# A change to a kernel

A Trainium2 kernel in raw Bass for eight cores. Each change is traced through the code before it is run; then its result is given, and at the end why.

## The inputs

From the reference program:

~~~python
D_MODEL = 1024
BATCH = 1
SEQ = 1024
DEPTH = 1
DEC_BATCH = 1
DEC_SEQ = 512
PAST_LEN = 128
GRID_W = 64
HEAD_DIM = 64
ATTN_HEADS = 8
ATTN_KV_HEADS = 2
ATTN_GROUP = ATTN_HEADS // ATTN_KV_HEADS
ATTN_WIDTH = ATTN_HEADS * HEAD_DIM
KV_WIDTH = ATTN_KV_HEADS * HEAD_DIM
Q_BLOCK = 128
ROPE_THETA = 10000.0
RWKV_HEADS = 8
RWKV_HEAD = 64
RWKV_WIDTH = RWKV_HEADS * RWKV_HEAD
DECAY_LORA = 64
AAA_LORA = 64
GATE_LORA = 128
N_DIR = 2
LNX_EPS = 64e-5
N_BRANCH = 2
D_FF = ((-(-8 * D_MODEL // 3) + 255) // 256) * 256
NORM_EPS = 1e-6
OFF_Q = 0
OFF_K = OFF_Q + ATTN_WIDTH
OFF_V = OFF_K + KV_WIDTH
OFF_R = OFF_V + KV_WIDTH
OFF_RK = OFF_R + RWKV_WIDTH
OFF_RV = OFF_RK + RWKV_WIDTH
OFF_WD = OFF_RV + RWKV_WIDTH
OFF_AD = OFF_WD + N_DIR * DECAY_LORA
OFF_GD = OFF_AD + N_DIR * AAA_LORA
OFF_GATE = OFF_GD + GATE_LORA
IN_COLS = OFF_GATE + N_BRANCH * D_MODEL
SHIFT_COLS = OFF_GATE - OFF_R
kernel_name = "hybrid_axial_gqa_rwkv7_bidir_encoder"
_drawn_inputs = setup_inputs
def setup_inputs(seed: int = 0) -> dict:
    key = jax.random.key(seed)
    ks = jax.random.split(key, 32)
    nrm = lambda k, shape, s: jax.random.normal(k, shape, jnp.float32) * s
    gain = lambda k, shape: 1.0 + 0.05 * jax.random.normal(k, shape, jnp.float32)
    L = DEPTH
    return {
        "x_prompt": nrm(ks[0], (BATCH, SEQ, D_MODEL), 1.0),
        "x_sample": nrm(ks[1], (DEC_BATCH, DEC_SEQ, D_MODEL), 1.0),
        "ln_mix_pre": gain(ks[2], (L, D_MODEL)),
        "ln_mix_post": gain(ks[3], (L, D_MODEL)),
        "ln_ffn_pre": gain(ks[4], (L, D_MODEL)),
        "ln_ffn_post": gain(ks[5], (L, D_MODEL)),
        "w_in": nrm(ks[6], (L, D_MODEL, IN_COLS), D_MODEL ** -0.5),
        "q_gain": gain(ks[7], (L, HEAD_DIM)),
        "k_gain": gain(ks[8], (L, HEAD_DIM)),
        "shift_mu": jax.random.uniform(ks[9], (L, SHIFT_COLS), jnp.float32),
        "w0": jax.random.uniform(ks[10], (L, N_DIR, RWKV_WIDTH), jnp.float32, -6.0, 0.0),
        "w_up": nrm(ks[11], (L, N_DIR, DECAY_LORA, RWKV_WIDTH), 0.5 * DECAY_LORA ** -0.5),
        "a0": nrm(ks[12], (L, N_DIR, RWKV_WIDTH), 0.2),
        "a_up": nrm(ks[13], (L, N_DIR, AAA_LORA, RWKV_WIDTH), 0.2 * AAA_LORA ** -0.5),
        "g_up": nrm(ks[14], (L, GATE_LORA, RWKV_WIDTH), GATE_LORA ** -0.5),
        "k_k": 0.85 + nrm(ks[15], (L, RWKV_WIDTH), 0.05),
        "k_a": gain(ks[16], (L, RWKV_WIDTH)),
        "r_k": nrm(ks[17], (L, RWKV_HEADS, RWKV_HEAD), 0.1),
        "lnx_w": gain(ks[18], (L, RWKV_WIDTH)),
        "lnx_b": nrm(ks[19], (L, RWKV_WIDTH), 0.01),
        "w_branch": nrm(ks[20], (L, N_BRANCH, ATTN_WIDTH, D_MODEL), ATTN_WIDTH ** -0.5),
        "w_out": nrm(ks[21], (L, D_MODEL, D_MODEL), D_MODEL ** -0.5),
        "w_ffn_in": nrm(ks[22], (L, D_MODEL, 2 * D_FF), D_MODEL ** -0.5),
        "w_ffn_out": nrm(ks[23], (L, D_FF, D_MODEL), D_FF ** -0.5),
    }
def setup_inputs(seed=0):
    import zlib
    import numpy as np
    out = dict(_drawn_inputs(seed))
    spreads = {}
    factors = {'q_gain': 8.0, 'k_gain': 8.0, 'w_up': 2.75, 'lnx_b': 26.205, 'k_k': 3.248, 'lnx_w': 3.169}
    for name, (base, spread) in spreads.items():
        noise = np.random.default_rng([zlib.crc32(name.encode()), seed]).standard_normal(out[name].shape)
        drawn = base * np.exp(spread * noise) if base else spread * noise
        out[name] = __import__('jax').numpy.asarray(drawn.astype(out[name].dtype))
    for name, factor in factors.items():
        out[name] = (out[name] * factor).astype(out[name].dtype)
    return out
~~~

## The kernel

This version passes the check below. Parts that the changes do not touch are left out, as marked.

~~~python
from contextlib import ExitStack
import numpy as np
import concourse.bass as bass
from concourse import mybir
F32 = mybir.dt.float32
F32R = mybir.dt.float32r
ALU = mybir.AluOpType
ACT = mybir.ActivationFunctionType
AX = mybir.AxisListType
P = 128
CORES = 8
D = 1024
KD = D // P
N_PROMPT, N_SAMPLE = 1024, 512
TB = 256
NB = N_PROMPT // TB
NPRE = NB - 1
# ... lines 18 to 23 left out
HD = 64
# ... lines 25 to 44 left out
OWN_BLOCKS = [*B_R, *B_Q, B_GD]
# ... lines 46 to 52 left out
def product(pe, out, w, x, kt, start=True, stop=True):
    for k in range(kt):
        for part, (a, b) in enumerate(((0, 0), (1, 0), (0, 1))):
            mm = pe.matmul(out, w[a](k), x[b](k), start=start and k == 0 and part == 0,
                           stop=stop and k == kt - 1 and part == 2)
    return mm
class Steps:
    def __init__(self, sem, rounds):
        self.sem, self.at, self.ends, n = sem, {}, [], 0
# ... lines 62 to 73 left out
    def done(self, ins, rnd, name):
        assert self.order[self.next] == (rnd, name), ((rnd, name), self.order[self.next])
        self.next += 1
        ins.then_inc(self.sem, 1)
# ... lines 78 to 112 left out
def preparation(a, sem, kind, const, scaled, at, uT, wd_s, ad_s, gd_s, lora_ready, stored, bonus_s=None, gt_s=None, lent=None):
# ... lines 114 to 134 left out
    PR = lent["PR"] if OWN else a.ps("PR", [P, 1024])
# ... lines 136 to 180 left out
    def act_piece(act, u, piece):
        p = u
        done = lambda ins, name: act_prep.done(ins, u, name)
# ... lines 184 to 186 left out
        one = TB if OWN else PRE
        def sigmoids(tile, base, off):
            for b in range(parts):
                ins = act.activation(tile[:, b * TB:(b + 1) * TB], PR[:, off + b * TB:off + (b + 1) * TB],
                                     ACT.Sigmoid, bias=par_of(base + b, p))
            return ins
        if piece == 0:
            if u:
                act.wait_ge(dve_prep.sem, dve_prep.value(u - 1, "before"))
# ... lines 196 to 218 left out
        if piece == 8:
            dve_did("before")
            if OWN:
                for name, tile, srcs in (("er", er_s, ((cum_s, -C), (sig_s, C))),
# ... lines 223 to 226 left out
                    for d, (src, scale) in enumerate(srcs):
                        t = slice(d * TB, (d + 1) * TB)
                        ins = act.activation(tile[:, t], src[:, t], ACT.Exp, scale=scale)
                    done(ins, name)
            else:
                done(act.activation(ea_s[:, :], sig_s[:, :], ACT.Exp, scale=-C), "ea")
                done(act.activation(eb_s[:, :], cum_s[:, :], ACT.Exp, scale=C), "eb")
            if OWN:
                for tile in (scaled.mid, scaled.end):
                    act.activation(tile[:, p, :, :], tile[:, p, :, :], ACT.Exp, scale=-C).then_inc(exps_done, 1)
            else:
                for tile in (mid_s, end_s):
                    act.activation(tile[:, p, :], tile[:, p, :], ACT.Exp, scale=-C).then_inc(exps_done, 1)
# ... lines 240 to 254 left out
    def dve_piece(dve, u, piece):
        p = u
        done = lambda ins, name: dve_prep.done(ins, u, name)
# ... lines 258 to 262 left out
        one = TB if OWN else PRE
# ... lines 264 to 281 left out
        if piece == 2:
            act_did("sig")
            for c in range(w // P):
                t = slice(c * P, (c + 1) * P)
                ins = dve.tensor_tensor_scan(cum_s[:, t], ones_s[:, :], sig_s[:, t], 0.0, ALU.mult, ALU.add)
            done(ins, "cum")
# ... lines 288 to 315 left out
            done(dve.tensor_tensor(sig_s[:, 0:w], cum_s[:, 0:w], sig_s[:, 0:w], ALU.subtract), "before")
# ... lines 317 to 345 left out
    def pe_piece(pe, u, piece):
        done = lambda ins, name: pe_prep.done(ins, u, name)
# ... lines 348 to 354 left out
        one = TB if OWN else PRE
# ... lines 356 to 399 left out
class Rope:
    def __init__(self, a, sem, const, scaled, at, bank, k_att, q_out, q_free):
        self.const, self.at, self.bank, self.q_free = const, at, bank, q_free
# ... lines 403 to 430 left out
    def act_step(self, act, what, u, *_):
# ... lines 432 to 435 left out
        if what == "root":
# ... lines 437 to 440 left out
            act.activation(self.rms[:, :], self.bank[:, 0:CB * NB * 2], ACT.Sqrt, scale=1.0 / HD, bias=self.eps[:, :])\
                .then_inc(self.roots, 1)
    def dve_step(self, dve, what, u, *g):
# ... lines 444 to 449 left out
        if what == "scale":
# ... lines 451 to 453 left out
            dve.scalar_tensor_tensor(out=self.x[u][:, t], in0=self.x[u][:, t], scalar=self.gains[:, u:u + 1], in1=self.bank[:, :],
# ... lines 455 to 459 left out
        if what == "add":
# ... lines 461 to 465 left out
            dve.tensor_tensor(self.out[u](g[0]), self.bank[:, :], self.cos[:, t], ALU.add).then_inc(self.added, 1)
    def pe_step(self, pe, what, u, *g):
        if what == "sum":
# ... lines 469 to 471 left out
            for t in range(N // P):
                mm = pe.matmul(self.bank[:, 2 * t:2 * t + 2], self.o[:, t * P:(t + 1) * P], self.const.hs[:, 0:P:HD],
                               start=True, stop=True)
            mm.then_inc(self.sums, 1)
        if what == "turn":
# ... lines 477 to 480 left out
            for i in range(0, N // self.PARTS, P):
                mm = pe.transpose(self.bank[:, i:i + P], self.o[:, t.start + i:t.start + i + P], self.const.id[:, :])
            mm.then_inc(self.turned, 1)
        if what == "swap":
# ... lines 485 to 488 left out
            pe.matmul(self.bank[:, :], self.swap, self.sin[:, self.half(g[0])], start=True, stop=True).then_inc(self.swapped, 1)
def project(nc, const, uT, scaled, wd_s, ad_s, k_att, br_s, gt_s, at):
    ctx = ExitStack()
    with ctx:
        a = Arena(nc, ctx, "pr")
        sem = lambda name: ctx.enter_context(nc.semaphore("pr_" + name))
# ... lines 495 to 521 left out
        first = lambda b: NPRE if b in OWN_BLOCKS else 0
        PRODUCTS = [(b, g) for b in range(NB_IN) for g in range(first(b), NB)]
# ... lines 524 to 529 left out
        def z_tile(b):
# ... lines 531 to 533 left out
            tile = z_s[:, b % 2, :, :] if z_of(b) is None else z_of(b).rearrange("p (g n) -> p g n", g=NB)
            return tile[:, first(b):NB, :]
# ... lines 536 to 548 left out
        CHAIN = {0: ("square",), 2: ("sum",), 3: ("root",), 4: ("spread",), 6: ("turn", 0), 7: ("scale", 0), 8: ("turn", 1),
                 9: ("scale", 1), 10: ("rotate",)}
# ... lines 551 to 569 left out
        with nc.Block() as block:
            @block.sync
            def _(sp):
# ... lines 573 to 576 left out
                def begin(b, g):
                    if g == first(b) and b + 2 < NB_IN:
                        load(b + 2)
                def end(b, g):
# ... lines 581 to 583 left out
                    if g == NB - 1 and z_of(b) is None:
                        sp.wait_ge(mixed, b + 1)
                        sp.dma_start(uT[b][:, first(b) * TB:N], z_tile(b)).then_inc(z_stored[b % 2], 16)
# ... lines 587 to 603 left out
            def _(pool):
                def end(b, g):
                    if g == NB - 1:
                        u = u_s[b % 2][:, first(b):NB, :]
# ... lines 608 to 610 left out
                        pool.tensor_tensor(t_s[:, first(b):NB, :], u[:, :, 0:TB], u[:, :, 2:HALO], ALU.add).then_inc(neighbours, 1)
# ... lines 612 to 620 left out
            def _(act):
# ... lines 622 to 626 left out
                def begin(b, g):
                    if g == first(b) and b + 1 < NB_IN:
                        split(b + 1)
                def end(b, g):
# ... lines 631 to 633 left out
                    if z_of(b) is None and any(i < b and i % 2 == b % 2 for i in STORED):
                        wait_stored(act, b - 2)
                    act.activation(z_tile(b), u_s[b % 2][:, first(b):NB, 1:TB + 1], ACT.Copy, scale=mu1[:, b:b + 1])\
# ... lines 637 to 641 left out
                for g in range(NB):
                    for i in range(QUARTERS):
                        act.wait_ge(x_in[i], 16 * (g + 1))
                        for k in range(i * QK, (i + 1) * QK):
                            act.activation(h_hi[:, k, g, :], x_s[:, i, k % QK, :], ACT.Copy, scale=ln_s[:, k:k + 1])\
# ... lines 647 to 650 left out
                    act.activation(rms[:, g, :], pre.PR[:, g % 2 * 512:g % 2 * 512 + HALO], ACT.Sqrt, scale=1.0 / D,
# ... lines 652 to 658 left out
            def _(dve):
# ... lines 660 to 665 left out
                def begin(b, g):
                    if g == first(b) and b + 1 < NB_IN:
                        split(b + 1)
                def end(b, g):
                    n = at_product[b, g]
                    dve.wait_ge(product_done, n + 1)
                    if b >= 2 and g == first(b):
                        dve.wait_ge(mixed, b - 1)
                        dve.wait_ge(middles, b - 1)
                    if b == 0:
                        dve.wait_ge(rstds, g + 1)
                    dve.tensor_tensor(u_s[b % 2][:, g, :], u_ps[n % BANKS][:, 0:HALO], rms[:, g, :], ALU.mult)\
                        .then_inc(u_scaled, 1)
                    if g == NB - 1:
                        dve.wait_ge(middles, b + 1)
                        dve.wait_ge(neighbours, b + 1)
                        z = z_tile(b)
                        dve.scalar_tensor_tensor(out=z, in0=t_s[:, first(b):NB, :], scalar=muh[:, b:b + 1], in1=z,
                                                 op0=ALU.mult, op1=ALU.add).then_inc(mixed, 1)
                dve.memset(rope.eps[:, :], EPS).then_inc(rope.eps_set, 1)
                dve.memset(eps_s[:, :], EPS)
                dve.wait_ge(par_in, 32)
                dve.tensor_scalar(mu1[:, :], mu_s[:, :], -1.0, 1.0, ALU.mult, ALU.add)
                dve.tensor_scalar(muh[:, :], mu_s[:, :], 0.5, None, ALU.mult).then_inc(mu_ready, 1)
                dve.wait_ge(mu_ready, 1)
                for g in range(NB):
                    for k in range(KD):
                        dve.wait_ge(h_hi_ready, KD * g + k + 1)
                        dve.scalar_tensor_tensor(out=h_lo[:, k, g, :], in0=x_s[:, k // QK, k % QK, :], scalar=ln_s[:, k:k + 1],
                                                 in1=h_hi[:, k, g, :].bitcast(F32), op0=ALU.mult, op1=ALU.subtract)\
                            .then_inc(h_lo_ready, 1)
                    if g == 0:
                        split(0)
                    dve.wait_ge(stds, g + 1)
                    dve.reciprocal(rms[:, g, :], rms[:, g, :]).then_inc(rstds, 1)
                dve.wait_ge(const_in, const.LOADED)
                dve.tensor_scalar(const.rkh[:, :], const.par[:, R_K, :], 0.5, None, ALU.mult)
                dve.tensor_scalar(const.ka1[:, :], const.par[:, K_A, :], -1.0, 1.0, ALU.mult, ALU.add).then_inc(par_ready, 1)
                dve.wait_ge(par_ready, 1)
                def piece(u, i):
                    if u == 2 and i == 10:
                        dve.wait_ge(rope.with_cos, 2)
                        dve.wait_ge(rope.with_sin, 2)
                    if u == 3 and i == 10:
                        dve.wait_ge(rope.added, 2 * rope.PARTS)
                    pre.dve(dve, u, i)
                walk(begin, end, piece, lambda *w: rope.dve_step(dve, *w))
            @block.tensor
            def _(pe):
                def sum_squares(g):
                    for n in range(g * QUARTERS, (g + 1) * QUARTERS):
                        pe.wait_ge(squares, n + 1)
                        if g >= 2:
                            pe.wait_ge(stds, g - 1)
                        for k in range(QK):
                            mm = pe.matmul(pre.PR[:, g % 2 * 512:g % 2 * 512 + HALO], const.ones[:, :], sq_s[:, n % RING, k, :],
                                           start=n % QUARTERS == 0 and k == 0, stop=n % QUARTERS == QUARTERS - 1 and k == QK - 1)
                        mm.then_inc(sums, 1)
                def begin(b, g):
                    n = at_product[b, g]
                    if b == 0:
                        sum_squares(g)
                        pe.wait_ge(h_lo_ready, KD * (g + 1))
                    if g == first(b):
                        pe.wait_ge(w_lo_ready, b + 1)
                    if n >= BANKS:
                        pe.wait_ge(u_scaled, n - BANKS + 1)
                    product(pe, u_ps[n % BANKS][:, 0:HALO],
                            (lambda k: w_hi[b % 2][:, k, :], lambda k: w_lo[b % 2][:, k, :]),
                            (lambda k: h_hi[:, k, g, :], lambda k: h_lo[:, k, g, :]), KD).then_inc(product_done, 1)
                pe.wait_ge(ones_in, 16)
                walk(begin, nothing, lambda u, i: pre.pe(pe, u, i), lambda *w: rope.pe_step(pe, *w))
def attend_and_prepare(nc, const, first_tiles, banks, begin, scaled, br_s, gt_s, wd_s, ad_s, k_att, uT, at):
    ctx = ExitStack()
    with ctx:
        a = Arena(nc, ctx, "at")
        sem = lambda name: ctx.enter_context(nc.semaphore("at_" + name))
        n = N
        head = lambda h: slice(h * P, (h + 1) * P)
        TG = 512
        NT, NG = n // P, n // TG
        NI = NT * NG
        SCALE = HD ** -0.5
        U2 = range(GROUPS)
        q_hi, q_lo, k_hi, k_lo = (a.sb(m, [P, n], F32R) for m in ("q_hi", "q_lo", "k_hi", "k_lo"))
        qu_s, ku_s = first_tiles.qu, first_tiles.ku
        vals_s = first_tiles.vals
        rec = k_att[0:HD, 0:TG]
        va = [a.sb(f"va{i}", [P, NT, P]) for i in U2]
# ... lines 755 to 761 stand in the diff
        second, third = (a.ps(m, [P, n]) for m in ("second", "third"))
        bank = lambda tile, i: tile[:, i * TG:(i + 1) * TG]
        parts = [slice(g * TG, (g + 1) * TG) for g in range(NG)]
        gd_s = first_tiles.UL[:, :, :].rearrange("p j i -> p (j i)")
        lora_in, lora_ready = sem("lora_in"), sem("lora_ready")
        def wait_lora(pe):
            pe.wait_ge(lora_ready, 1)
        own = preparation(Arena(nc, ctx, "po"), lambda name: ctx.enter_context(nc.semaphore("po_" + name)), "own",
                          const, scaled, at, uT, wd_s, ad_s, gd_s, wait_lora, lambda sp, b: None, br_s[:, KW:2 * KW, :], gt_s,
# ... lines 771 to 776 stand in the diff
            sem(m) for m in ("scored", "max_ready", "max_joined", "max_turned", "row_ready"))
        hi_ready, lo_ready = sem("hi_ready"), sem("lo_ready")
        shifted, exp_ready, summed, norm_step = sem("shifted"), sem("exp_ready"), sem("summed"), sem("norm_step")
        ATTEND = [("parts", 0)]
        ATTEND += [("max", 0, t) for t in range(NT)] + [("values", i) for i in range(NT // 2)] + [("row", 0)]
        ATTEND += [("shift", 0, kt) for kt in range(NT)] + [("parts", 1)]
        for g in range(NG):
            for h in range(2):
                ATTEND.append(("sum", 0, g, h))
                ATTEND += [("max", 1, (2 * g + h) * NT // 4 + i) for i in range(NT // 4)]
        ATTEND += [("row", 1)] + [("shift", 1, kt) for kt in range(NT)]
        for g in range(NG):
            ATTEND.insert(ATTEND.index(("shift", 1, g + 1)), ("normal", 0, g))
        ATTEND += [("sum", 1, 0, 0), ("sum", 1, 0, 1), ("sum", 1, 1, 0), ("normal", 1, 0), ("sum", 1, 1, 1), ("normal", 1, 1)]
        NORMED, PREPARED = ATTEND.index(("parts", 0)), ATTEND.index(("shift", 1, NT - 4))
        FRONTS, SENDS = Begin.FRONTS, Begin.SENDS
        BEGIN = {("shift", 1, NT - 3): FRONTS[0] + SENDS[0] + FRONTS[1] + SENDS[1], ("shift", 1, NT - 1): FRONTS[2],
                 ("sum", 1, 0, 0): FRONTS[3], ("sum", 1, 0, 1): Begin.SOLVE}
        def walk(prep, attend, start):
            work = [(u, piece) for u in range(PAIRS) for piece in range(PIECES)]
            done = 0
            for i, step in enumerate(ATTEND):
                attend(*step)
                while done < len(work) and done < (i - NORMED) * len(work) / (PREPARED - NORMED):
                    prep(*work[done])
                    done += 1
                for s in BEGIN.get(step, ()):
                    start(*s)
        def start(eng, function):
            def run(what, r, n):
                if (what, r, n) == Begin.FRONTS[0][0]:
                    own.finished(eng)
                function(eng, what, r, n)
            return run
        with nc.Block() as block:
            @block.sync
            def _(sp):
                for u in U2:
                    for t in range(2):
                        sp.dma_start(qx[u][0:HD, :].rearrange("c (i h n) -> c i h n", h=2, n=TB)[:, :, t, :],
                                     q_in[u][t * HD:(t + 1) * HD, :, :]).then_inc(heads_in[u], 16)
# ... lines 818 to 825 stand in the diff
                sp.dma_start(gd_s[:, :], uT[B_GD][:, PRE:N]).then_inc(lora_in, 16)
                sp.dma_start(vals_s[:, :], uT[B_V]).then_inc(vals_in, 16)
                begin.load(sp)
# ... lines 829 to 834 stand in the diff
            @block.scalar
            def _(act):
                def attend(what, u, *i):
                    if what == "parts":
                        if u:
                            act.wait_ge(shifted, u * NI)
                        if u:
                            act.wait_ge(heads_in[u], 48)
                        act.activation(k_hi[0:HD, :], kx[u][0:HD, :], ACT.Copy).then_inc(hi_ready, 1)
                        if u == 0:
                            act.wait_ge(heads_in[u], 32)
                        act.activation(q_hi[0:HD, :], qx[u][0:HD, :], ACT.Copy).then_inc(hi_ready, 1)
                        if u == 0:
                            act.wait_ge(lora_in, 16)
                            act.activation(gd_s[:, :], gd_s[:, :], ACT.Sigmoid).then_inc(lora_ready, 1)
                    if what == "shift":
                        kt = i[0]
                        for g in range(NG):
                            act.wait_ge(shifted, u * NI + kt * NG + g + 1)
                            if u and g == 0:
                                act.wait_ge(summed, u * NG)
                            act.activation(e_s[:, kt, g * TG:(g + 1) * TG], bank(second, g), ACT.Exp, scale=SCALE)\
                                .then_inc(exp_ready, 1)
                walk(lambda u, i: own.act(act, u, i), attend, lambda *_: None)
            @block.vector
            def _(dve):
# ... lines 861 to 870 stand in the diff
                            for h in U2:
                                ins = dve.tensor_copy(va[h][:, t, 0:HD], bank(third, t % 2)[:, h * HD:(h + 1) * HD])
                            ins.then_inc(va_ready, 1)
                    if what == "parts":
                        for m, (x, hi, lo) in enumerate(((kx[u], k_hi, k_lo), (qx[u], q_hi, q_lo))):
                            dve.wait_ge(hi_ready, u * 2 + m + 1)
                            dve.tensor_tensor(lo[0:HD, :], x[0:HD, :], hi[0:HD, :].bitcast(F32), ALU.subtract)\
                                .then_inc(lo_ready, 1)
                    if what == "parts" and u:
                        row = q_hi[HD:HD + 1, :]
                        dve.tensor_scalar(row, row.bitcast(F32), 0.0, None, ALU.mult).then_inc(rows_set, 1)
                    if what == "max":
                        t = i[0]
                        for g in range(NG):
                            dve.wait_ge(scored, u * NI + t * NG + g + 1)
                            dve.tensor_reduce(mx[u][:, t, g:g + 1], bank(first, g), AX.X, ALU.max).then_inc(max_ready, 1)
                    if what == "row":
                        dve.wait_ge(max_ready, (u + 1) * NI)
                        dve.tensor_tensor(mx[u][:, :, 0], mx[u][:, :, 0], mx[u][:, :, 1], ALU.max).then_inc(max_joined, 1)
                        dve.wait_ge(max_turned, u + 1)
                        dve.tensor_scalar(q_hi[HD:HD + 1, :], second[0:1, :], -1.0, None, ALU.mult).then_inc(row_ready, 1)
                    if what == "normal":
                        g = i[0]
                        n0 = (u * NG + g) * 2
                        dve.wait_ge(summed, u * NG + g + 1)
                        if n0:
                            dve.wait_ge(norm_step, n0)
                        dve.reciprocal(rec, bank(third, g)[HD:P, :]).then_inc(norm_step, 1)
                        dve.wait_ge(norm_step, n0 + 1)
                        for j in range(TG // TB):
                            h = u * GH + g * (TG // TB) + j
                            cols = slice(j * TB, (j + 1) * TB)
                            ins = dve.tensor_tensor(br_s[h % 2 * HD:h % 2 * HD + HD, h // 2, :], bank(third, g)[0:HD, cols],
                                                    rec[:, cols], ALU.mult)
                        ins.then_inc(norm_step, 1)
                walk(lambda u, i: own.dve(dve, u, i), attend, start(dve, begin.dve))
            @block.tensor
            def _(pe):
                def attend(what, u, *i):
                    if what == "values":
                        pe.wait_ge(vals_in, 16)
                        for t in (2 * u, 2 * u + 1):
                            if t >= 2:
                                pe.wait_ge(va_ready, t - 1)
                            pe.transpose(bank(third, t % 2)[:, 0:P], vals_s[:, t * P:(t + 1) * P], id_s[:, :]).then_inc(v_turned, 1)
                    if what == "max":
                        t = i[0]
                        if t == 0:
                            pe.wait_ge(hi_ready, u * 2 + 2)
                            pe.wait_ge(rows_set, u + 1)
# ... lines 921 to 927 stand in the diff
                        if u:
                            pe.wait_ge(exp_ready, u * NI)
                        for t in range(NT):
                            mm = pe.matmul(second[0:1, t * P:(t + 1) * P], mx[u][:, t, 0:1], id_s[:, :], start=True, stop=True)
                        mm.then_inc(max_turned, 1)
                    if what == "shift":
                        kt = i[0]
# ... lines 935 to 947 stand in the diff
                            pe.wait_ge(va_set, 32)
                            pe.wait_ge(va_ready, NT)
                        if u and h == 0:
                            pe.wait_ge(norm_step, ((u - 1) * NG + g + 1) * 2)
                        for kt in range(h * NT // 2, (h + 1) * NT // 2):
                            pe.wait_ge(exp_ready, u * NI + (kt + 1) * NG)
                            mm = pe.matmul(bank(third, g), va[u][:, kt, :], e_s[:, kt, g * TG:(g + 1) * TG],
                                           start=kt == 0, stop=kt == NT - 1)
                        if h:
                            mm.then_inc(summed, 1)
                walk(lambda u, i: own.pe(pe, u, i), attend, start(pe, begin.pe))
BLOCK = 16
NBLK = P // BLOCK
SOLVED = 2 * 4 * NBLK
AHEAD = 4
FIRST_SLOTS = 4
FRONT, SCAN = 5, 6
LEVELS = 3
class First:
    def __init__(self, a):
        self.causal = a.sb("causal", [P, 2, 2, P])
        self.same, self.eye = a.sb("same", [P, P]), a.sb("eye", [SOLVED, BLOCK * BLOCK])
        self.slots = a.sb("abk", [P, FIRST_SLOTS * 16 * P])
        part = lambda i, n: self.slots[:, i * 8 * P:(i + n) * 8 * P]
        self.qu, self.ku, self.vals, self.small, self.sq_up, self.work = (
            part(0, 1), part(1, 1), part(2, 1), part(3, 1), part(4, 1), part(5, 3))
        self.UL = a.sb("UL", [2 * SOLVED, BLOCK, BLOCK])
        self.Zb, self.prod = (a.sb(m, [SOLVED, BLOCK, BLOCK]) for m in ("Zb", "prod"))
        self.Zc = [a.sb(f"Zc{i}", [P, 4, BLOCK]) for i in range(2)]
    def lent(self, banks):
        tiles = {m: self.small[:, i * TB:(i + 1) * TB] for i, m in enumerate("kvr")}
        tiles["sq"], tiles["up"] = self.sq_up[:, 0:TB], self.sq_up[:, TB:TB + NUP_OWN * P].rearrange("p (a n) -> p a n", n=P)
        return dict(tiles, work=self.work, PR=banks)
class Begin:
    FRONTS = [[("front", 0, n) for n in range(FRONT - 1)], [("front", 1, n) for n in range(FRONT - 1)],
              [("front", 2, n) for n in range(FRONT - 1)], [("front", 3, n) for n in range(FRONT - 1)]]
    LATER = [("front", 2, FRONT - 1), ("front", 3, FRONT - 1)]
    SENDS = [[("front", r, FRONT - 1)] for r in range(2)]
    SOLVE = [("solve", 0, part) for part in range(3)]
    def __init__(self, load, sync, dve, pe):
        self.load, self.sync, self.dve, self.pe = load, sync, dve, pe
def recurrence(nc, ctx, const, y_s, S_own, ring, scaled, first, banks, blocks_a, blocks_z, fetch_end, at):
    sem = lambda name: ctx.enter_context(nc.semaphore("rw_" + name))
    D2 = R2 = range(2)
    PP = PAIRS // 2
    ROUNDS = [("pre", pp, s) for pp in range(PP) for s in range(SLOTS_PRE)]
    ROUNDS += [("own", p, i) for p in range(PAIRS) for i in range(CB)]
    NR = len(ROUNDS)
    NM = NR // 2
    own = lambda r: ROUNDS[r][0] == "own"
    pair_of = lambda r, d: ROUNDS[r][1] if own(r) else 2 * ROUNDS[r][1] + d
    step_of = lambda r: ROUNDS[r][2]
    def chunk(r, d):
        i = step_of(r)
        if own(r):
            i = CB - 1 - i if d else i
            return i, SLOTS_PRE + i
        return i, i
    direction = lambda r, d: d if own(r) else 0
    def quarters(r, d):
        e = direction(r, d)
        return half(e), half(1 - e)
    hs_s, id_s = const.hs, const.id
    causal_s, same_s, eye_s = first.causal, first.same, first.eye
    SL, SZ = AHEAD + 3, 4
    slot = lambda tile: tile.rearrange("p (m d n) -> p m d n", m=2, d=2)
    abk_s = [slot(first.slots[:, i * 16 * P:(i + 1) * 16 * P]) for i in range(FIRST_SLOTS)]
    ab = lambda r, d, i: abk_s[r % SL][:, 0, d, head(i)]
    ak = lambda r, d, i: abk_s[r % SL][:, 1, d, head(i)]
    U_s, L_s = first.UL[0:SOLVED, :, :], first.UL[SOLVED:2 * SOLVED, :, :]
    Zb_s, prod_s, Zc_s = first.Zb, first.prod, first.Zc
    Zt_s = prod_s
    FR = [banks[:, i * 4 * P:(i + 1) * 4 * P] for i in D2]
    head = lambda h: slice(h * P, (h + 1) * P)
    half = lambda h: slice(h * HD, (h + 1) * HD)
    heads = lambda ap: ap.rearrange("p (h n) -> p h n", n=P)
    def x(r, d, name, q=slice(0, P)):
        i = chunk(r, d)[0]
        cols = slice(i * P, (i + 1) * P)
        if own(r):
# ... lines 1028 to 1031 left out
        sem(m) for m in ("tables_in", "masks_in", "zeroed", "entered", "fetched"))
    rounds = lambda pre, own_: [own_ if own(r) else pre for r in range(NR)]
    same = lambda names: [names] * NR
# ... lines 1035 to 1046 left out
    both = [f"{i}{d}" for i in R2 for d in D2]
# ... lines 1048 to 1069 left out
        for _, r, n in Begin.LATER:
# ... lines 1071 to 1095 left out
        at = ((2 * d + rr) * 2 + h) * NBLK
# ... lines 1097 to 1155 left out
    def solve_blocks(dve, m, part):
        done = lambda ins, name: dve_solve.done(ins, m, name)
# ... lines 1158 to 1217 left out
    def run():
        with ExitStack() as stage:
# ... lines 1220 to 1224 left out
            T = [[a.sb(f"T{i}{d}", [P, 2 * P]) for d in D2] for i in R2]
            p_s, u_s = ([a.sb(f"{m}{d}", [P, P]) for d in D2] for m in "pu")
            S_pre = a.sb("S_pre", [P, 2, P])
            SN = [a.ps(f"SN{i}") for i in D2]
            INV = [[a.ps(f"INV{i}{d}") for d in D2] for i in R2]
            S = lambda r, d: S_own[:, pair_of(r, d), d, :] if own(r) else S_pre[:, d, :]
            with nc.Block() as block:
# ... lines 1232 to 1256 left out
                def _(act):
# ... lines 1258 to 1277 left out
                    def scan(r, n):
                        for d in D2:
# ... lines 1280 to 1285 left out
                            if n == 4 and goes_on(r):
                                p, s = pair_of(r, d), step_of(r)
                                act.wait_ge(pe_scan.sem, pe_scan.value(r, f"ys_{d}"))
                                for h in range(2):
                                    q = half(h)
                                    scale = scaled.between[q, p, d:d + 1] if own(r) else scaled.keep[q, p, s:s + 1]
                                    ins = act.activation(S(r, d)[q, q], SN[d][q, q], ACT.Copy, scale=scale)
                                act_scan.done(ins, r, f"S_{d}")
                    walk(nothing, nothing, turn, level, scan)
                @block.vector
                def _(dve):
                    def front(r, n):
                        mask_front(dve, r, n)
                        if ("front", r, n) == Begin.LATER[0]:
                            for tile in (S_pre, S_own, y_s):
                                ins = dve.memset(tile[:], 0.0)
                            ins.then_inc(zeroed, 1)
                            dve.wait_ge(zeroed, 1)
                    def level(m, n, part):
                        for i in R2:
                            r = 2 * m + i
                            for d in D2:
                                bank = INV[i][d]
                                first, second = quarters(r, d)
                                if part == "T" and n == END:
                                    dve.wait_ge(pe_level.sem, pe_level.value(m, f"T{n}_{i}{d}"))
                                    dve_level.done(dve.tensor_copy(T[i][d][second, 0:P], bank[second, 0:P]), m, f"T{n}_{i}{d}")
                                elif part == "T":
# ... lines 1314 to 1317 left out
                                    dve_level.done(dve.tensor_tensor(heads(T[i][d][:, :]), heads(bank[:, 0:2 * P]), mask, ALU.mult),
                                                   m, f"T{n}_{i}{d}")
                                if part == "X":
                                    dve.wait_ge(pe_level.sem, pe_level.value(m, f"X{n}_{i}{d}"))
                                    xs = X[r % SZ][:, d, :]
                                    dve_level.done(dve.tensor_tensor(xs, bank[:, 2 * P:4 * P], xs, ALU.add), m, f"X{n}_{i}{d}")
                                if part == "end":
                                    dve.wait_ge(pe_level.sem, pe_level.value(m, f"Z{n}_{i}{d}"))
                                    dve_level.done(dve.tensor_copy(
                                        heads(Z[r % SZ][first, d, :])[:, :, second],
                                        bank[first, 2 * P:3 * P].rearrange("p (h n) -> p h n", h=2)), m, f"Z{n}_{i}{d}")
                    def scan(r, n):
# ... lines 1330 to 1335 left out
                        for d in D2:
# ... lines 1337 to 1342 left out
                            if n == 5 and taken(r):
# ... lines 1344 to 1347 left out
                                for h in range(2):
                                    q = half(h)
                                    ins = dve.scalar_tensor_tensor(
                                        out=S_own[q, p, 0, q], in0=SN[d][q, q], scalar=scaled.left[q, p, k:k + 1],
                                        in1=S_own[q, p, 0, q], op0=ALU.mult, op1=ALU.add)
                                    if not goes_on(r):
                                        ins = dve.tensor_scalar(S_own[q, p, 1, q], SN[d][q, q], scaled.right[q, p:p + 1], None, ALU.mult)
                                dve_scan.done(ins, r, f"take_{d}")
                    walk(front, lambda m, part: solve_blocks(dve, m, part), nothing, level, scan)
                @block.tensor
                def _(pe):
# ... lines 1359 to 1376 left out
                    def level(m, n, part):
                        done = lambda ins, name: pe_level.done(ins, m, name)
                        for i in R2:
                            r = 2 * m + i
                            for d in D2:
                                xs = lambda h: X[r % SZ][:, d, head(h)]
                                zs = lambda h: Z[r % SZ][:, d, head(h)]
                                tile, bank = T[i][d], INV[i][d]
                                first, second = quarters(r, d)
                                if part == "T":
# ... lines 1387 to 1392 left out
                                    for h in range(2):
                                        if n == END:
                                            mm = pe.matmul(bank[second, half(h)], ab(r, d, h)[first, second],
                                                           xs(h)[first, first], start=True, stop=True)
                                        else:
                                            mm = pe.matmul(bank[:, head(h)], ab(r, d, h), xs(h), start=True, stop=True)
                                    done(mm, f"T{n}_{i}{d}")
                                if part == "X":
                                    pe.wait_ge(dve_level.sem, dve_level.value(m, f"T{n}_{i}{d}"))
                                    for h in range(2):
                                        mm = pe.matmul(bank[:, head(2 + h)], zs(h), tile[:, head(h)], start=True, stop=True)
                                    done(mm, f"X{n}_{i}{d}")
                                if part == "Z":
                                    pe.wait_ge(dve_level.sem, dve_level.value(m, f"X{n}_{i}{d}"))
                                    for h in range(2):
                                        mm = pe.transpose(bank[:, head(h)], xs(h), id_s[:, :])
                                    done(mm, f"Z{n}_{i}{d}")
                                if part == "end":
                                    pe.wait_ge(dve_level.sem, dve_level.value(m, f"T{n}_{i}{d}"))
                                    for h in range(2):
                                        mm = pe.matmul(bank[first, 2 * P + h * HD:2 * P + (h + 1) * HD], tile[second, half(h)],
                                                       zs(h)[second, second], start=True, stop=True)
                                    done(mm, f"Z{n}_{i}{d}")
                    def scan(r, n):
                        done = lambda ins, name: pe_scan.done(ins, r, name)
# ... lines 1418 to 1471 left out
    at = 2 * KD * TB
# ... lines 1473 to 1480 left out
def finish(nc, yT, br_s, y_s, gt_s, spare, weights, const):
    ctx = ExitStack()
    with ctx:
        a = Arena(nc, ctx, "fi")
        sem = lambda name: ctx.enter_context(nc.semaphore("fi_" + name))
# ... lines 1486 to 1489 left out
        T = TB
# ... lines 1491 to 1545 left out
        with nc.Block() as block:
# ... lines 1547 to 1566 left out
            def _(act):
# ... lines 1568 to 1573 left out
                def root(n):
                    act.wait_ge(sums, n + 1)
                    act.activation(std[:, :], SUM, ACT.Sqrt, scale=1.0 / D, bias=eps_s[:, :]).then_inc(stds, 1)
                def high_parts(ln):
                    for k in range(KD):
                        act.activation(h_hi[:, k, :], x_s[:, k, :], ACT.Copy, scale=ln[:, k:k + 1]).then_inc(h_hi_ready, 1)
# ... lines 1580 to 1586 left out
                for j in range(JOBS):
# ... lines 1588 to 1593 left out
                    if j == 0:
                        act.wait_ge(stat, 4)
                        act.activation(var[:, :], var[:, :], ACT.Sqrt, scale=1.0 / HD, bias=lnx_eps[:, :]).then_inc(y_stds, 1)
# ... lines 1597 to 1614 left out
                    if j == J_FFN - 1:
                        root(OUT)
                        for k in range(KD):
                            act.wait_ge(added, k + 1)
                            act.activation(h_hi[:, k, :], x_s[:, k, :], ACT.Copy, scale=ln_s[2][:, k:k + 1]).then_inc(h_hi_ready, 1)
# ... lines 1620 to 1623 left out
            def _(dve):
# ... lines 1625 to 1643 left out
                def branch(b):
# ... lines 1645 to 1649 left out
                    ins = dve.scalar_tensor_tensor(out=o, in0=o, scalar=par_s[:, LN_B, b:b + 1],
                                                   in1=gt_s[:, b, :], op0=ALU.add, op1=ALU.mult)
                    if b == KW - 1:
                        ins.then_inc(br_ready, 1)
# ... lines 1654 to 1674 left out
                def gather_x2():
                    dve.wait_ge(squares, KD + 1)
                    for i, half in enumerate((KD // 2, KD // 4, KD // 8)):
                        if i:
                            dve.wait_ge(halved, i)
                        ins = dve.tensor_tensor(sq_s[:, 0:half, :], sq_s[:, 0:half, :], sq_s[:, half:2 * half, :], ALU.add)
                        ins.then_inc(halved if half > 1 else gathered, 1)
# ... lines 1682 to 1689 left out
                def scale(n, k):
# ... lines 1691 to 1697 left out
                for j in range(JOBS):
# ... lines 1699 to 1714 left out
                    if kind == "branch":
# ... lines 1716 to 1719 left out
                        for b, tile in enumerate((p_s, q_s)):
                            ins = dve.tensor_tensor(tile[k % 2][:, :], ga_s[:, b, k, :], branch_ps(k, b), ALU.mult)
                        ins.then_inc(gated, 1)
# ... lines 1723 to 1750 left out
                    if j == J_FFN - 1:
                        invert(OUT)
                        LEAD = 4
                        for k in range(KD + LEAD):
                            if k < KD:
                                scale(0, k)
                            if k >= LEAD:
                                low_part(1, ln_s[2], k - LEAD)
                    if j == JOBS - 1:
                        invert(FFN)
                        for k in range(KD):
                            scale(1, k)
# ... lines 1763 to 1766 left out
            def _(pe):
# ... lines 1768 to 1772 left out
                for j in range(JOBS):
                    kind, k, i, kt = kind_of(j)
                    whi, wlo = w_hi[j % RING], w_lo[j % RING]
                    def part(out, w0, n, xs, x0=0, **flags):
                        return product(pe, out, (lambda k: whi[:, w0 + k, :], lambda k: wlo[:, w0 + k, :]),
# ... lines 1778 to 1843 left out
class Share:
# ... lines 1845 to 1849 left out
        before = [(b, False) for b in range(self.block)]
        after = [(b, True) for b in range(n_blocks - 1, self.block, -1)]
# ... lines 1852 to 1858 left out
    def places(self):
        return np.concatenate([np.full(TB, -1) if b is None else self.tokens(*b, 0)
# ... lines 1861 to 1887 left out
def core_constants(share):
# ... lines 1889 to 1905 left out
    if share.turn is not None:
# ... lines 1907 to 1914 left out
def layout(inputs):
# ... lines 1916 to 1940 left out
    for core in range(CORES):
        share = Share(core)
        x = np.pad(f["x_prompt" if share.prompt else "x_sample"], ((1, 1), (0, 0)))
        xs = [np.zeros((HALO, D), np.float32) if b is None else x[share.tokens(*b, 1) + 1]
              for b in share.prefix + [(share.block, False)]]
        dirs = [int(b is not None and b[1]) for b in share.prefix]
# ... lines 1947 to 1954 left out
def build(nc, shapes):
    at = {n: nc.dram_tensor(n, shape, F32, kind="ExternalInput").ap() for n, shape in shapes.items()}
# ... lines 1957 to 1961 left out
    with nc.sbuf_tensor("branches", [P, 2 * KW, TB], F32) as br_s, nc.sbuf_tensor("rw_gate", [P, KW, TB], F32) as gt_s, \
# ... lines 1963 to 1965 left out
        with ExitStack() as ctx:
            scaled = Scaled(Arena(nc, ctx, "sc"), spare)
            with nc.sbuf_tensor("states", [P, PAIRS, 2, P], F32) as states, nc.sbuf_tensor("ring", [P, 2, 4 * P], F32) as ring:
# ... lines 1969 to 1972 left out
                with ExitStack() as own:
                    scaled.add_own(Arena(nc, own, "so"))
                    first = First(Arena(nc, own, "rf"))
                    banks = own.enter_context(nc.psum_tensor("rw_FR", [P, 8 * P], F32))
                    begin, go_on = recurrence(nc, own, const, y_s, states, ring, scaled, first, banks, blocks_a, blocks_z,
                                              lambda sp, fetched: fetch(sp, spare, at, fetched), at)
                    attend_and_prepare(nc, const, first, banks, begin, scaled, br_s, gt_s, wd_s, ad_s, k_att, uT, at)
# ... lines 1980 to 1990 left out
~~~

## The check

Each version is built for the chip and then run in the instruction-level simulator with its race detector on. The run must end, and the outputs must be finite and agree with the reference within bounds. A version can fail by a data race, a semaphore race, a deadlock, NaN or inf, wrong values, a read of memory that it has not written, or a refusal by the build. The simulator fills memory that was never written with NaN and refuses most reads of bytes that still belong to an earlier tile.

## Change 1, to the kernel above

~~~diff
--- before.py
+++ after.py
@@ -755,7 +755,7 @@
         e_s = a.sb("e", [P, NT, n])
         kx, qx = (k_att, ku_s), (e_s[:, 1, :], qu_s)
         q_in = [tile[:, 0:GH // 2 * TB].rearrange("p (i n) -> p i n", n=TB) for tile in (wd_s, ad_s)]
-        ROWS = HD + 2
+        FILLED = HD + 2
         after = 3 * TB + P
         mx = [first_tiles.small[:, after + i * NI:after + (i + 1) * NI].rearrange("p (t g) -> p t g", g=NG) for i in U2]
         first = a.ps("first", [P, n])
@@ -771,6 +771,7 @@
                           first_tiles.lent(banks))
         hs_s, id_s = const.hs, const.id
         heads_in = [sem(f"heads_in{u}") for u in U2]
+        rows_clear, low_rows_set = sem("rows_clear"), sem("low_rows_set")
         rows_in, rows_set, vals_in, va_set = sem("rows_in"), sem("rows_set"), sem("vals_in"), sem("va_set")
         v_turned, va_ready = sem("v_turned"), sem("va_ready")
         scored, max_ready, max_joined, max_turned, row_ready = (
@@ -818,8 +819,9 @@
                     if u:
                         sp.dma_start(kx[u][0:HD, :], k_att[HD:P, :]).then_inc(heads_in[u], 16)
                     else:
+                        sp.wait_ge(rows_clear, 2)
                         for tile, rows in ((qu_s, "q_rows"), (ku_s, "k_rows")):
-                            sp.dma_start(tile[HD:ROWS, :], at[rows][0:ROWS - HD]).then_inc(rows_in, 16)
+                            sp.dma_start(tile[HD:FILLED, :], at[rows][0:FILLED - HD]).then_inc(rows_in, 16)
                         own.sync_start(sp)
                 for i in range(2):
                     sp.wait_ge(const.u_stored[i], stored_by(max(b for b in STORED if b % 2 == i)))
@@ -829,6 +831,12 @@
                 walk(lambda u, i: own.sync(sp, u, i), lambda *_: None, start(sp, begin.sync))
             @block.gpsimd
             def _(pool):
+                for tile in (qu_s, ku_s):
+                    pool.memset(tile[HD:P, :], 0.0).then_inc(rows_clear, 1)
+                pool.wait_ge(rows_in, 32)
+                for tile, rows in ((q_lo, qu_s), (k_lo, ku_s)):
+                    pool.tensor_scalar(tile[HD:P, :], rows[HD:P, :], 0.0, None, ALU.mult).then_inc(low_rows_set, 1)
+                pool.wait_ge(low_rows_set, 2)
                 for u in U2:
                     pool.dma_start(va[u][:, :, HD:P], at["valid"].rearrange("p (t n) -> p t n", t=NT)).then_inc(va_set, 16)
                 walk(lambda u, i: own.pool(pool, u, i), lambda *_: None, lambda *_: None)
@@ -861,10 +869,9 @@
                 def attend(what, u, *i):
                     if what == "parts" and u == 0:
                         dve.wait_ge(rows_in, 32)
-                        for tile, rows, scale in ((q_hi, qu_s, 1.0), (k_hi, ku_s, 1.0), (q_lo, qu_s, 0.0), (k_lo, ku_s, 0.0)):
-                            ins = dve.tensor_scalar(tile[HD:ROWS, :], rows[HD:ROWS, :], scale, None, ALU.mult)
-                            if tile is k_hi:
-                                ins.then_inc(rows_set, 1)
+                        for tile, rows in ((q_hi, qu_s), (k_hi, ku_s)):
+                            ins = dve.tensor_copy(tile[HD:P, :], rows[HD:P, :])
+                        ins.then_inc(rows_set, 1)
                     if what == "values":
                         for t in (2 * u, 2 * u + 1):
                             dve.wait_ge(v_turned, t + 1)
@@ -921,7 +928,7 @@
                         for g in range(NG):
                             if u * NI + t * NG + g >= 2:
                                 pe.wait_ge(max_ready, u * NI + t * NG + g - 1)
-                            pe.matmul(bank(first, g), q_hi[0:ROWS, t * P:(t + 1) * P], k_hi[0:ROWS, g * TG:(g + 1) * TG],
+                            pe.matmul(bank(first, g), q_hi[:, t * P:(t + 1) * P], k_hi[:, g * TG:(g + 1) * TG],
                                       start=True, stop=True).then_inc(scored, 1)
                     if what == "row":
                         pe.wait_ge(max_joined, u + 1)
@@ -935,13 +942,14 @@
                         if kt == 0:
                             pe.wait_ge(row_ready, u + 1)
                             pe.wait_ge(lo_ready, u * 2 + 2)
+                            pe.wait_ge(low_rows_set, 2)
                         for g in range(NG):
                             j = u * NI + kt * NG + g
                             if j >= 2:
                                 pe.wait_ge(exp_ready, j - 1)
                             keys, queries = slice(kt * P, (kt + 1) * P), slice(g * TG, (g + 1) * TG)
-                            product(pe, bank(second, g), (lambda _: k_hi[0:ROWS, keys], lambda _: k_lo[0:ROWS, keys]),
-                                    (lambda _: q_hi[0:ROWS, queries], lambda _: q_lo[0:ROWS, queries]), 1).then_inc(shifted, 1)
+                            product(pe, bank(second, g), (lambda _: k_hi[:, keys], lambda _: k_lo[:, keys]),
+                                    (lambda _: q_hi[:, queries], lambda _: q_lo[:, queries]), 1).then_inc(shifted, 1)
                     if what == "sum":
                         g, h = i
                         if u == 0 and h == 0:
~~~

### Trace

1. The diff, hunk by hunk.
- `ROWS` becomes `FILLED` (66).
- Two semaphores are added, `rows_clear` and `low_rows_set`.
- SP waits `rows_clear >= 2` before the two row DMAs into `qu_s[64:66]` and `ku_s[64:66]`.
- Pool gains two memsets of `qu_s/ku_s[64:128]`, a wait on `rows_in`, two multiplies by 0.0 into `q_lo/k_lo[64:128]`, and a wait on its own results, all ahead of the `va` DMAs.
- DVE drops four `tensor_scalar`s and gets two `tensor_copy`s into `q_hi/k_hi[64:128]`.
- PE "max" reads all 128 rows of `q_hi/k_hi`.
- PE "shift" waits for `low_rows_set` and reads all 128 rows of the four tiles.

2. The name. Does any use of `ROWS` survive? It was used in the row DMAs, the DVE fill, the "max" matmul and the "shift" product. All four are rewritten, and the rest of `attend_and_prepare` has no other use. This closes.

3. The clear and the DMA over it.
- `qu_s` and `ku_s` are `part(0, 1)` and `part(1, 1)` of `slots`: 8*128 = 1024 columns each, and n = 4*256 = 1024.
- Pool writes partitions 64..127 of each, and each memset adds 1 to `rows_clear`. SP waits for 2, which needs both increments.
- The DMAs then write partitions 64 and 65 and add 16 each, so `rows_in` reaches 32 only when both have landed in full.
- DVE and Pool wait for 32, which also orders them after the memsets through SP.
- Rows 66..127 therefore hold 0.0, and rows 64..65 hold the constants. The source `at[rows][0:2]` has the same extent as before. No unwritten byte is read.

4. Could this hang?
- Pool's first instructions are the memsets, with no wait ahead of them.
- SP, in its u = 0 trip, issues two head DMAs, waits for 2, then issues the row DMAs.
- Pool passes 32, does two multiplies, passes `low_rows_set` 2, and goes on to `va` and `own.pool`.
- Nothing SP needs before the row DMAs comes from Pool except the memsets. `va_set` still reaches 32, only later. There is no cycle.

5. Do the memsets collide with the head DMAs? At u = 1 SP writes `qx[1][0:HD, :]` and `kx[1][0:HD, :]`, which are partitions 0..63 of `qu_s` and `ku_s`. The memsets, copies and multiplies touch 64..127. At u = 0 the heads go to `e_s[0:64, 1, :]` and the keys come from `k_att`. These are disjoint.

6. Tiles lent to the preparation. `lent` gives it parts 3, 4 and 5..7 of `slots`; `mx` sits in part 3, `vals` is part 2. Parts 0 and 1 are not lent, so running `own` pieces do not overwrite the rows.

7. The high rows.
- DVE copies `q_hi`, then `k_hi`, and only the second copy adds 1 to `rows_set`. The Trainium skill gives VectorE a strict FIFO queue, and the increment fires with the later copy. The passing form also counted once, at `k_hi`, second in its list.
- PE "max" at u = 0, t = 0 waits `hi_ready >= 2` (rows 0..63 of both tiles) and `rows_set >= 1`. All 128 rows are written.
- At u = 1, row 64 of `q_hi` is multiplied by 0.0 and `rows_set` becomes 2. Rows 65..127 are kept, because ACT rewrites only 0..63. PE waits for 2.
- `k_hi` rows 64..127 never change after u = 0.

8. The low rows.
- Pool writes `q_lo/k_lo[64:128]` as rows times 0.0, and DVE writes `lo[0:64]`; partitions differ.
- PE at kt = 0 waits `lo_ready >= 2` and `low_rows_set >= 2`. For u = 1 it waits for 4 and 2, and the upper rows persist.
- For kt = 1..7, PE's own program order carries the earlier waits. Every byte in the product has a writer and a wait.

9. Operands.
- The multiply on Pool reads SBUF F32 and writes SBUF F32R, at partition 64 over 64 partitions. GpSimd is barred from PSUM, and no operand is there.
- The output tiles are declared F32R, as they were for DVE's multiply, so the producer's declared dtype is unchanged. The DVE copy from F32 to F32R likewise writes the declared dtype.
- Two consecutive Pool instructions might be unordered across Q7 cores. The multiply reads the partitions the memset wrote, and the `rows_in` wait stands between them anyway.
- The matmul operands have K = 128 and M = 128 with N = 512: one 2 KiB bank, as before.

10. Values. Rows 66..127 contribute 0*0 in all three terms of `product`. Rows 64 and 65 contribute as before: high copies instead of times 1.0, low parts plus or minus zero. Row 64 of `q_hi` still gets the negated maximum in "row". Scores do not change.

11. Reuse of `slots` by the recurrence.
- `abk_s[0]` is columns 0..2047, exactly `qu_s` and `ku_s`. The fronts start after `("shift", 1, 5)`. Could Pool's reads of the rows still be unordered with DVE's writes there?
- PE waited for `low_rows_set` 2 before the u = 0 shifts, and added to `summed` after the u = 0 sums. DVE waits `summed >= 1` and then 2 in the normals inserted before `("shift", 1, 1)` and `("shift", 1, 2)`. DVE is thus behind Pool's reads before any front.

12. What lay under `qu_s` earlier.
- Projection stores from `z_s` signal `z_stored`, and SP here waits on `const.u_stored` only after the row DMAs. Pool's memset has no such wait.
- Could it overwrite a tile whose store is still reading? The passing code's own unwaited DMAs into `qu_s[0:64, :]` and rows 64..65 would already write where any such store reads: same columns, with `z_s` tiles spanning all partitions.
- The Trainium skill says an earlier descriptor has finished reading when a later one on the same engine and queue completes, which would shelter a DMA but not a memset. Whether `z_s` lies there, and whether the projection drains, is in left-out lines. The printed lines show no collision, so this stays a residual risk.

13. Semaphore count. Two are added to an unprinted total, so no sum can be formed. SBUF and PSUM sizes do not change.

14. Weighing. Every row the wider matmuls read is written and waited for, the extra products are zeros, and the new waits form no cycle. The riskiest new access is PE's read of `q_lo/k_lo[64:128]`, closed by `pe.wait_ge(low_rows_set, 2)`. What remains is the early memset over memory of the previous stage, with nothing printed against it. The forecast is that the version passes.

Verdict before the run: it passes the check (chance of passing: 84 in 100).

### Result

The version passed the check. It also gave the right result on a Trainium2 chip.

## Why change 1 passed

A near version failed with a data race:

~~~text
RaceCondition: Serialization hazard (Pool instruction with Q7 core 0 reading SBUF partitions 64-79 then Pool instruction with Q7 core 4 reading SBUF partitions 64-79): the earlier instruction is Pool instruction #57 and engine Pool is only synchronized with Pool instructions through #54 when the current instruction issues; two Q7 cores both reading, or both writing, the same 16 SBUF partitions at the same time can corrupt data and hang the Pool engine (seen on trn2 hardware). Make the Pool engine wait for the earlier instruction's completion before it issues the current one.
Earlier instruction:
[cut]
~~~

From that version to this one:

~~~diff
--- before.py
+++ after.py
@@ -837,4 +837,5 @@
                 for tile, rows in ((q_lo, qu_s), (k_lo, ku_s)):
                     pool.tensor_scalar(tile[HD:P, :], rows[HD:P, :], 0.0, None, ALU.mult).then_inc(low_rows_set, 1)
+                pool.wait_ge(low_rows_set, 2)
                 for u in U2:
                     pool.dma_start(va[u][:, :, HD:P], at["valid"].rearrange("p (t n) -> p t n", t=NT)).then_inc(va_set, 16)
~~~

The delicate place is on Pool itself. `pool.tensor_scalar(tile[HD:P, :], rows[HD:P, :], 0.0, None, ALU.mult)` starts at partition 64. A Pool compute instruction counts its Q7 cores from the operand's start, so core 0 reads partitions 64-79 there. An instruction starting at partition 0 gives those same partitions to core 4.

The near version lacked only `pool.wait_ge(low_rows_set, 2)`. Its message names instruction #57, with core 0 reading 64-79, and a later Pool instruction, with core 4 reading 64-79, while Pool was synchronized only through #54. The earlier one is a multiply: core 0 on 64-79 means a start at partition 64, the memsets read nothing, and the multiplies are the only Pool compute that the added wait newly orders. The later one, with core 4 on 64-79, starts at partition 0 and comes after the place of that wait, so it is likely in `own.pool`, whose body is left out.

The added wait holds Pool's queue until both multiplies have completed, before the `va` DMAs and `own.pool`. The memsets also start at 64, and they are closed through SP: `sp.wait_ge(rows_clear, 2)` precedes the row DMAs, whose 32 counts Pool awaits. The two multiplies share a start, so each core keeps its own partitions.

The deciding rule, that two cores reading the same 16 partitions need a completion wait, comes from the message. The GPSIMD page gives the neighbouring rule, that consecutive Pool instructions are no barrier between cores, for a read after a write.

The trace in hindsight. The forecast was right. Steps 3, 4, 7 and 8 closed the writers, waits and cycles that PE and DVE depend on. Step 9 raised the Q7 hazard but tested it only for memset against multiply. Multiply against the later `own.pool` reads was never tested, and step 4 passed the protecting wait only as a link in a possible cycle.

One sentence of step 14 is false: "The riskiest new access is PE's read of `q_lo/k_lo[64:128]`". It is Pool's read of `rows[HD:P, :]`, closed by `pool.wait_ge(low_rows_set, 2)`.

Step 12's doubt about earlier stores and step 13's about the semaphore total rested on left-out lines. The build and the race detector raised neither, and the chip's result was right.

To carry over. When a Pool compute instruction starting at a nonzero partition is added, check that Pool waits for its completion before a Pool instruction with another start partition reads the same partitions, even if both only read.
